# A change to a kernel

A Trainium2 kernel in raw Bass. Each change is traced through the code before it is run; then its result is given, and at the end why.

## The inputs

From the reference program:

~~~python
D_MODEL = 1024
BATCH = 1
SEQ = 512
DEPTH = 2
CHUNK = 64
N_META = 16
Q_BLOCK = 128
ROPE_THETA = 500000.0
NORM_EPS = 1e-6
POOL_WINDOWS = (2, 4, 8, 16)
POOL_GROUP = D_MODEL // 8
POOL_WIDTH = POOL_GROUP * len(POOL_WINDOWS)
DA_HEADS = 4
DA_DIM = 64
DA_VDIM = 2 * DA_DIM
DA_QK = DA_HEADS * 2 * DA_DIM
DA_WIDTH = DA_HEADS * DA_VDIM
DA_ROPE = DA_DIM // 4
DA_SUBLN_EPS = 1e-5
RW_HEAD = 64
RW_WIDTH = D_MODEL // 2
RW_HEADS = RW_WIDTH // RW_HEAD
RW_DECAY_LORA = 64
RW_A_LORA = 64
RW_GATE_LORA = 128
RW_SHIFT_WIDTH = 3 * RW_WIDTH + RW_DECAY_LORA + RW_A_LORA + RW_GATE_LORA
RW_SPLITS = (RW_WIDTH, 2 * RW_WIDTH, 3 * RW_WIDTH, 3 * RW_WIDTH + RW_DECAY_LORA,
             3 * RW_WIDTH + RW_DECAY_LORA + RW_A_LORA)
RW_GN_EPS = 64e-5
N_BRANCH = 3
BRANCH_WIDTH = 512
IN_PARTS = (POOL_WIDTH, DA_QK, DA_QK, DA_WIDTH, RW_SHIFT_WIDTH, N_BRANCH * D_MODEL)
IN_WIDTH = sum(IN_PARTS)
IN_SPLITS = tuple(int(s) for s in np.cumsum(IN_PARTS)[:-1])
D_FF = 2816
def setup_inputs(seed=0):
    out = dict(first_inputs(seed))
    for name, value in second_inputs(seed + 1).items():
        if name != "x":
            out[name + "_2"] = value
    return out
def setup_inputs(seed=0):
    import zlib
    import numpy as np
    out = dict(_drawn_inputs(seed))
    spreads = {}
    factors = {}
    for name, (base, spread) in spreads.items():
        noise = np.random.default_rng([zlib.crc32(name.encode()), seed]).standard_normal(out[name].shape)
        drawn = base * np.exp(spread * noise) if base else spread * noise
        out[name] = jnp.asarray(drawn.astype(out[name].dtype))
    for name, factor in factors.items():
        out[name] = (out[name] * factor).astype(out[name].dtype)
    return out
~~~

## The kernel

This version passes the check below. Parts that the changes do not touch are left out, as marked.

~~~python
import math
import numpy as np
import concourse.bass as bass
from concourse import mybir
from contextlib import ExitStack
F32 = mybir.dt.float32
F32R = mybir.dt.float32r
I32 = mybir.dt.int32
ALU = mybir.AluOpType
ACT = mybir.ActivationFunctionType
AX = mybir.AxisListType
MUL, ADD, SUB, MAX, MIN = ALU.mult, ALU.add, ALU.subtract, ALU.max, ALU.min
T = 528
# ... lines 14 to 19 left out
NB = 23
MINB = 8
def col_plan():
    at, n = {}, 0
    def add(name, w):
        nonlocal n
        at[name] = n
# ... lines 27 to 39 left out
    at, n = {}, 0
# ... lines 41 to 43 left out
        at[name] = (n, w)
# ... lines 45 to 47 left out
        at[name] = (m, w)
# ... lines 49 to 52 left out
    at, n = const_plan()
# ... lines 54 to 70 left out
    same = p // 64 == q // 64
# ... lines 72 to 76 left out
    S = np.zeros((128, T), np.float32)
# ... lines 78 to 103 left out
        self.sem, self.step, self.n, self.at, self.known = sem, step, 0, {}, False
    def done(self, key):
        self.n += self.step
        assert self.at.setdefault(key, self.n) == self.n, key
        return self.sem, self.step
# ... lines 109 to 113 left out
    def wait_ge(self, sem, value):
        if self.seen.get(sem.name, 0) < value:
            self.seen[sem.name] = value
            self.e.wait_ge(sem, value)
class Counting:
# ... lines 119 to 122 left out
    tensor_tensor_scan = preload_act_table_set = memset = reciprocal = activation = copy = sem_inc = op
# ... lines 124 to 130 left out
class Banks:
    def __init__(self, signals):
        self.s, self.at = signals, {}
# ... lines 134 to 136 left out
    def place(self, w, key, n=1, first=0):
# ... lines 138 to 142 left out
        self.await_empty(w, b, n)
        return b
    def await_empty(self, w, b, n=1):
        for x in range(b, b + n):
            if self.by[x]:
                name, key = self.by[x]
                w.wait_ge(*self.s[name][key])
    def emptied_by(self, b, n, name, key):
        for x in range(b, b + n):
            self.by[x] = (name, key)
class Slabs:
    def __init__(self):
        self.rows, self.index, self.n = [], {}, 0
    def restart(self):
        self.n = 0
    def use(self, key, pieces, ended, split=True, lo="lo_dve"):
# ... lines 159 to 164 left out
        assert self.index[key] == i
# ... lines 166 to 171 left out
NRING = 5
NHIGH = 4
SLAB = 1024
AHEAD = 3
# ... lines 176 to 182 stand in the diff
        o, w = self.cat[name]
        return self.K[:, o:o + w]
    def col(self, name, i=0, l=None):
        o = self.cols_at[name if l is None else (name, l)] + i
# ... lines 187 to 207 left out
def high_parts(k, e, w, upto):
    while k.hi_at < min(upto, len(k.slabs.rows)):
        i = k.hi_at
        k.hi_at += 1
        if k.slabs.rows[i][1]:
# ... lines 213 to 218 left out
            e.copy(k.highR[:, hs, 0:n], k.ring[:, i % NRING, 0:n]).then_inc(*k.s["hi"].done(i))
def low_parts(k, e, w, name, upto):
    while k.lo_at[name] < min(upto, len(k.slabs.rows)):
        i = k.lo_at[name]
        k.lo_at[name] += 1
        if k.slabs.rows[i][1] and k.slabs.rows[i][2] == name:
            n, hs = k.slabs.size(i), k.slabs.rows[i][4]
            w.wait_ge(*k.s["hi"][i])
            e.tensor_tensor(k.ringR[:, i % NRING, 0:n], k.ring[:, i % NRING, 0:n],
                            k.highR[:, hs, 0:n].bitcast(F32), SUB).then_inc(*k.s[name].done(i))
def mm(e, out, lhsT, rhs, start, stop):
    return e.matmul(out, lhsT, rhs, start=start, stop=stop, skip_group_check=True)
def mm3(e, out, w, x, start, stop):
    mm(e, out, w[0], x[0], start, False)
    mm(e, out, w[0], x[1], False, False)
    return mm(e, out, w[1], x[0], False, stop)
def project(k, e, w, m0, rhs, b, n=T, first=True, last=True):
    nk, ins = w[0].shape[1], None
# ... lines 237 to 241 left out
def project_two(k, e, w, slabs, rhs, made, at, n=T, cut=False):
    ins = [None, None]
    def product(i, q, hi):
# ... lines 245 to 247 left out
        ins[i] = mm3(e, k.PS[:, at[i] + hi, 0:ln], tuple(v[:, q, :] for v in k.views(slabs[i])[0]), rhs(q, a, ln),
                     q == 0, q == 7)
# ... lines 250 to 261 left out
    ins = None
    for hi, (a, ln) in enumerate(HALVES[n]):
        ins = mm(e, k.PS[:, b + hi, 0:ln], mat, src[:, a:a + ln], first, last)
    return ins
def rms_pe(k, e, w, st, dst, n, summed=True):
    s = k.s
    k.banks.await_empty(w, 0, 2)
# ... lines 269 to 303 left out
def normed_act(k, e, w, st, dst, key):
    for q in range(8):
        for name, cols in pieces(q):
            w.wait_ge(*k.s["rms_dve"][st, "scaled", name])
            e.copy(dst(q)[:, cols], k.H[:, q, cols]).then_inc(*k.s["part_act"].done(key + (name,)))
def normed_dve(k, e, w, q, high, key):
    for name, cols in pieces(q):
        w.wait_ge(*k.s["part_act"][key + (name,)])
        e.tensor_tensor(k.HR[:, q, cols], k.H[:, q, cols], high(q)[:, cols].bitcast(F32), SUB).then_inc(
            *k.s["part_dve"].done(key + (name,)))
def rms_dve(k, e, w, st, src, dst, rs, gname, l, low=None):
# ... lines 315 to 326 left out
        self.log, self.events, self.over, self.last_calls = [], [], False, 0
# ... lines 328 to 337 left out
def gate_pe(k, e, w, l, i):
# ... lines 339 to 345 left out
    for hi, (a, ln) in enumerate(HALVES[T - FIRST[l]]):
        k.banks.await_empty(w, 6 + hi)
# ... lines 348 to 394 left out
def fill_act(k, e, w, l, at):
    s, f = k.s, k.fill[l]
    slabs, events = f.log[at]
    while k.fill_at["act"] < events:
        what, i, hi = f.events[k.fill_at["act"]]
# ... lines 400 to 425 left out
def fill_dve(k, e, w, l, at):
    s, f = k.s, k.fill[l]
    low_parts(k, e, w, "lo_dve", f.log[at][0] + AHEAD - 1)
    while k.fill_at["dve"] < f.log[at][1]:
        what, g, hi = f.events[k.fill_at["dve"]]
# ... lines 431 to 450 left out
STEPS = [12, 4, 5, 6, 7, 0, 1, 2, 3, 8, 9, 10, 11, 13]
DECAY = -math.exp(-0.5)
def inputs_pe(k, e, w, l):
    s, banks = k.s, k.banks
    P, A, V = s["lin_pe"], s["lin_act"], s["lin_dve"]
# ... lines 456 to 475 left out
    slab = lambda i: k.slabs.use(("lin", l, i), [("w_in", (l,), 0, 8, (16 + STEPS[i]) * 128, 128)],
# ... lines 477 to 496 left out
    s, at = k.s, k.banks.at
    P, A, V = s["lin_pe"], s["lin_act"], s["lin_dve"]
# ... lines 499 to 537 left out
    s, at = k.s, k.banks.at
    P, A, V = s["lin_pe"], s["lin_act"], s["lin_dve"]
# ... lines 540 to 633 left out
def core_pe(k, e, w, l, fill):
    s, banks = k.s, k.banks
    P, V, A = s["core_pe"], s["core_dve"], s["core_act"]
# ... lines 637 to 639 left out
    for j, (t0, n) in enumerate(TILES):
# ... lines 641 to 655 left out
        def product(name, left, right, by):
# ... lines 657 to 730 left out
        for q in range(4):
            u = lambda part: lambda rows, g: U[1][rows, 4 * g + q, 64 * part:64 * part + 64]
            pq = lambda kind: lambda rows, g: k.bPQ[rows, 8 * g + 4 * kind + q, 0:cw]
            tok = lambda x: lambda rows, g: x[rows, q, 64 * g:64 * g + 64]
# ... lines 735 to 767 left out
    s, at = k.s, k.banks.at
    P, V, A = s["core_pe"], s["core_dve"], s["core_act"]
# ... lines 770 to 805 left out
    s, at = k.s, k.banks.at
    P, V, A = s["core_pe"], s["core_dve"], s["core_act"]
# ... lines 808 to 814 left out
        cut = lambda x: x[0:n, :, 0:cw]
# ... lines 816 to 925 left out
    s, at = k.s, k.banks.at
# ... lines 927 to 952 left out
def attention_pe(k, e, w, l, fill):
    s, banks = k.s, k.banks
    P, V, A = s["att_pe"], s["att_dve"], s["att_act"]
# ... lines 956 to 969 left out
    for half in range(2):
# ... lines 971 to 1002 left out
    def turned(u):
        j, h = UNITS[u]
        n = TILES[j][1]
        banks.await_empty(w, 4, 2)
        w.wait_ge(*V[l, "ab", u])
        for kt in range(j + 1):
            k0, kn = TILES[kt]
            out = k.PS[0:kn, 5, 0:n] if kt == 0 else k.PS[0:kn, 4, (kt - 1) * 128:(kt - 1) * 128 + n]
            ins = e.transpose(out, k.AB[u % 2][0:n, k0:k0 + kn], k.c("id")[0:n, 0:n])
        ins.then_inc(*P.done((l, "turned", u)))
# ... lines 1013 to 1040 left out
def attention_act(k, e, w, l, fill):
    s, at = k.s, k.banks.at
    P, V, A = s["att_pe"], s["att_dve"], s["att_act"]
# ... lines 1044 to 1050 left out
    for half in range(2):
# ... lines 1052 to 1060 left out
    def turned(u):
        j, h = UNITS[u]
        n = TILES[j][1]
        w.wait_ge(*P[l, "turned", u])
        ins = e.copy(k.AT[u % 2][0:16, 0, 0:n], k.PS[0:16, 5, 0:n])
        if j:
            ins = e.copy(k.AT[u % 2][:, 1:j + 1, 0:n], k.PS[:, 4, 0:128 * j].rearrange("p (a t) -> p a t", a=j))
        ins.then_inc(*A.done((l, "at", u)))
# ... lines 1069 to 1111 left out
    for it in range(3):
# ... lines 1113 to 1116 left out
def attention_dve(k, e, w, l, fill):
    s, at = k.s, k.banks.at
    P, V, A, G = s["att_pe"], s["att_dve"], s["att_act"], s["att_pool"]
# ... lines 1120 to 1123 left out
    for m in range(8):
        low_parts(k, e, w, "lo_dve", k.slabs.index["qk", l, m] + AHEAD)
        raw, rt = k.raw_qk[m % 2], k.rot_qk[m % 2]
# ... lines 1127 to 1139 left out
    for half in range(2):
# ... lines 1141 to 1200 left out
    for n, src in ((2, k.Rf), (1, k.BD)):
        for q in range(4):
            high, low = k.branch(n, q)
# ... lines 1204 to 1206 left out
def attention_pool(k, e, w, l, fill):
# ... lines 1208 to 1210 left out
    for m in range(8):
        raw = k.raw_qk[m % 2]
# ... lines 1213 to 1233 left out
def layer_dve(k, e, w, l):
    low = lambda q: normed_dve(k, e, w, q, lambda q: k.XR[:, q], (l, "h"))
    low_parts(k, e, w, "lo_dve", k.slabs.index["lin", l, 1] + 1)
    rms_dve(k, e, w, ("mix", l), lambda q: k.X[:, q], lambda q: k.H[:, q], k.rs, "norm_mix", l, low)
def merge_pe(k, e, w, l):
    s, banks = k.s, k.banks
# ... lines 1240 to 1250 left out
    slab = lambda m: k.slabs.use(("out", l, m), [("w_out", (l,), 0, 8, m * 128, 128)], ("out_pe", (l, m)))
    rhs = lambda q, a, ln: (k.MH[:, q, t0 + a:t0 + a + ln], k.MR[:, q, t0 + a:t0 + a + ln])
    first = [slab(0), slab(1)]
    at = [banks.place(w, ("out", l, m), 2) for m in range(2)]
# ... lines 1255 to 1290 left out
def merge_dve(k, e, w, l):
    s, at = k.s, k.banks.at
    own, n_own = slice(FIRST[l], T), T - FIRST[l]
    low_parts(k, e, w, "lo_dve", k.slabs.index["branch", l, 0, BRANCHES[0]] + AHEAD)
    for q in range(4):
        high, low = k.branch(0, q)
# ... lines 1297 to 1337 left out
    s, banks = k.s, k.banks
# ... lines 1339 to 1345 left out
    s, at = k.s, k.banks.at
# ... lines 1347 to 1373 left out
def ffn_pe(k, e, w, l):
    s, banks = k.s, k.banks
    rms_pe(k, e, w, ("ffn", l), lambda q: k.H[:, q], T)
    beside, rest = ada_steps(l)
    slab = lambda f, p: k.slabs.use(("up", l, f, p), [("ffn_up", (l,), 0, 8, (22 * p + f) * 128, 128)],
# ... lines 1379 to 1414 left out
    s, at = k.s, k.banks.at
    A = s["ffn_act"]
# ... lines 1417 to 1459 left out
def ffn_dve(k, e, w, l):
    s, at = k.s, k.banks.at
    V = s["ffn_dve"]
# ... lines 1463 to 1468 left out
    low = lambda q: normed_dve(k, e, w, q, lambda q: k.HH[:, q], (l, "f"))
# ... lines 1470 to 1472 left out
    def part(f):
        w.wait_ge(*s["part_act"][l, "hf", f])
        high, low = k.gated(f)
# ... lines 1476 to 1529 left out
    s, banks = k.s, k.banks
# ... lines 1531 to 1533 left out
        ins = colsum(k, e, k.c("one"), src(q), b, 512, q == 0, q == nt - 1)
# ... lines 1535 to 1559 left out
def ln_dve(k, e, w, st, src, dst, rs, nt, width, after=None):
    s, at = k.s, k.banks.at
    V = s["ln_dve"]
# ... lines 1563 to 1576 left out
    A = k.s["ln_act"]
# ... lines 1578 to 1587 left out
    V = k.s["ln_dve"]
# ... lines 1589 to 1595 left out
    V = k.s["ln_dve"]
# ... lines 1597 to 1610 left out
def mixer_pe(k, e, w):
    s, banks = k.s, k.banks
# ... lines 1613 to 1617 left out
    slab = lambda m: k.slabs.use(("in2", m), [("w_in_2", (0,), 0, 8, m * 128, 128)], ("in2_pe", m))
# ... lines 1619 to 1631 left out
    P, V, A = s["hgrn_pe"], s["hgrn_dve"], s["hgrn_act"]
# ... lines 1633 to 1701 left out
    banks.next = 4
# ... lines 1703 to 1711 left out
def out2_pe(k, e, w):
    s, banks = k.s, k.banks
# ... lines 1714 to 1723 left out
    def slab(half, x):
        ended = ("slab", x) if half == 0 and x < 3 else ("z", half, 3)
        return k.slabs.use(("out2", 4 * half + x), [("w_out_2", (0,), 2 * x, 2, 512 * half, 512)], ("out2_pe", ended))
    def product(b, x, i, wv):
# ... lines 1728 to 1755 left out
def mixer_act(k, e, w):
    s, at = k.s, k.banks.at
    A, V, P = s["hgrn_act"], s["hgrn_dve"], s["hgrn_pe"]
# ... lines 1759 to 1778 left out
        elif kind in (0, 3):
# ... lines 1780 to 1821 left out
    def high(q):
# ... lines 1823 to 1858 left out
    for part in range(2):
# ... lines 1860 to 1864 left out
def mixer_dve(k, e, w):
    s, at = k.s, k.banks.at
    A, V, P, C = s["hgrn_act"], s["hgrn_dve"], s["hgrn_pe"], s["conv_dve"]
# ... lines 1868 to 1912 left out
    def spans(lev):
# ... lines 1914 to 1923 left out
        e.tensor_tensor(to_queries, upper, ref, SUB).then_inc(*V.done(("level", lev, "d")))
# ... lines 1925 to 1953 left out
        elif kind in (1, 3):
# ... lines 1955 to 1968 left out
    for h in range(4):
        w.wait_ge(*P["scores", 7, h])
        e.tensor_tensor(k.WK[h].rearrange("p (c t) -> p c t", c=4), k.PS[:, 4 + h, :].rearrange("p (c t) -> p c t", c=4),
                        k.c("id").unsqueeze(1).broadcast_to([128, 4, 128]), MUL).then_inc(*V.done(("masked", 7, h)))
# ... lines 1973 to 1975 left out
    def state(c):
# ... lines 1977 to 1982 left out
        else:
# ... lines 1984 to 1986 left out
            e.tensor_tensor(new, cur, k.DEm[:, :, c - 1:c].broadcast_to([128, 4, 128]), MUL).then_inc(
# ... lines 1988 to 2015 left out
    def low(q):
        w.wait_ge(*s["part_act"]["mixed", q])
        e.tensor_tensor(k.lowm[q // 4][:, q % 4], (k.OO if q < 4 else k.QF)[:, q % 4], k.GHm[:, q].bitcast(F32),
                        SUB).then_inc(*s["part_dve"].done(("mixed", q)))
    def own(i):
# ... lines 2021 to 2023 left out
        e.scalar_tensor_tensor(out=k.z[i].rearrange("p (a t) -> p a t", a=2), in0=k.PS[:, b:b + 2, :], scalar=ALPHA,
                               in1=k.row["b_out"].rearrange("p (a t) -> p a t", a=2), op0=MUL, op1=ADD).then_inc(
# ... lines 2026 to 2032 left out
    w.wait_ge(*s["row_a"]["ln1_b"])
    e.tensor_tensor(k.row["b_out"], k.row["b_out"], k.row["g1"], MUL).then_inc(*s["row_dve"].done("bias"))
# ... lines 2035 to 2045 left out
    def add(half, i):
# ... lines 2047 to 2051 left out
        e.tensor_tensor(t, k.PS[:, 4 * half + i, :], k.row["g1"][:, cols], MUL).then_inc(*O.done(("z", half, i, "scaled")))
# ... lines 2053 to 2058 left out
    for i in range(5):
# ... lines 2060 to 2062 left out
        if i:
            w.wait_ge(*s["row_b"]["sh2"])
# ... lines 2065 to 2070 left out
def mixer_pool(k, e, w):
    s = k.s
    w.wait_ge(*s["row_dve"]["mod"])
    e.dma_start(k.modrow, k.adab[0:48, 0:128]).then_inc(*s["row_mod"].done("mod"))
    def fetch(name, signal):
        part = {"g1": 16, "sh2": 24, "sc2": 32, "g2": 40}
        if name in part:
            src = k.modrow[part[name]:part[name] + 8].rearrange("a b -> (a b)")
        else:
            src = k.rowsin[("b_out", "ln1_g", "ln1_b", "ln2_g", "ln2_b").index(name)]
        e.dma_start(k.row[name], src.unsqueeze(0).broadcast_to([128, 1024])).then_inc(*s[signal].done(name))
    w.wait_ge(*s["hgrn_pe"]["scores", 6])
    w.wait_ge(*s["row_mod"]["mod"])
    for name in ("g1", "b_out", "ln1_g", "ln1_b"):
# ... lines 2085 to 2097 stand in the diff
    return x.rearrange("p t g e -> p (t g e)")
def q2(x):
    return x.rearrange("p t g e -> p (t g) e")
def tiles4(x):
    return x.rearrange("p (t g) -> p t g", t=4)
class Chain:
    def __init__(self, w, signal, stage):
        self.w, self.steps, self.stage, self.n = w, signal, stage, 0
    def after(self):
        if self.n:
            self.w.wait_ge(*self.steps[self.stage, self.n])
        self.n += 1
        return self.steps.done((self.stage, self.n))
# ... lines 2111 to 2115 left out
def routing_pe(k, e, w):
    s, banks = k.s, k.banks
    rw = k.colr("router_w_2", 0, 128).rearrange("p (k e) -> p k e", k=8)
    banks.await_empty(w, 4)
    for i in range(4):
        b = 2 * (i % 2)
        banks.await_empty(w, b, 2)
# ... lines 2123 to 2126 left out
        ins.then_inc(*s["route_pe"].done(("turned", i)))
        banks.emptied_by(b, 1, "route_act", ("turned", i, 0))
        banks.emptied_by(b + 1, 1, "route_act", ("turned", i, 1))
        for q in range(8):
            w.wait_ge(*s["route_act"]["turned", i, q // 4])
            ins = mm(e, k.PS[:, 4, 16 * i:16 * i + 16], k.uT[i % 2][:, q], rw[:, q, :], q == 0, q == 7)
        ins.then_inc(*s["route_pe"].done(("router", i)))
    banks.emptied_by(4, 1, "route_act", "sigmoid")
    banks.await_empty(w, 5)
    w.wait_ge(*s["route_dve"]["select"])
    w.wait_ge(*s["load"]["cst2"])
    sel = q3(k.R[5])
    mm(e, k.PS[:, 5, 0:64], k.c("tri"), q1(k.R[5]), True, False)
    for i in range(4):
        ins = mm(e, k.PS[:, 5, 16 * i + 16:80].rearrange("p (t e) -> p t e", e=16), k.c("one"),
# ... lines 2142 to 2160 stand in the diff
        k.banks.emptied_by(b, 1, "moe_dve", (0, "rows", part))
def routing_act(k, e, w):
    s = k.s
    w.wait_ge(*s["route_pe"]["router", 3])
    k.both = False
    e.activation(q1(k.R[0]), k.PS[:, 4, 0:64], ACT.Sigmoid).then_inc(*s["route_act"].done("sigmoid"))
def routing_dve(k, e, w):
    s = k.s
    R = k.R
# ... lines 2170 to 2177 left out
    D = s["route_dve"]
# ... lines 2179 to 2182 left out
    pair, more, same = k.pairs
# ... lines 2184 to 2198 left out
    e.tensor_tensor(tiles4(gs), tiles4(best), gm.unsqueeze(2).broadcast_to([128, 4, 4]), ALU.is_ge).then_inc(*t)
# ... lines 2200 to 2203 left out
    w.wait_ge(*D[step.ends()])
    e.scalar_tensor_tensor(out=q2(sel), in0=q2(rank), scalar=1.5, in1=gs.unsqueeze(2).broadcast_to([128, 16, 4]),
                           op0=ALU.is_lt, op1=MUL).then_inc(*D.done("select"))
    step = Chain(w, D, "weight")
    total, over_, cs = k.r4[1], k.r4[2], R[9]
    w.wait_ge(*D["select"])
# ... lines 2210 to 2219 left out
    e.tensor_tensor(q3(cmb), q3(cmb), over_.unsqueeze(2).broadcast_to([128, 4, 16]), MUL).then_inc(*t)
    t = step.after()
    e.tensor_tensor(k.picked, k.turn, q1(cmb).unsqueeze(1).broadcast_to([128, 2, 64]), MUL).then_inc(*t)
# ... lines 2223 to 2226 left out
    w.wait_ge(*s["route_pe"]["slots"])
    e.tensor_tensor(k.over4, k.PS[:, 5, 64:80].unsqueeze(2).broadcast_to([128, 16, 4]),
                    four.unsqueeze(1).broadcast_to([128, 16, 4]), ALU.is_gt).then_inc(*step.after())
# ... lines 2230 to 2234 left out
    e.tensor_tensor(first, ci, blocks, SUB).then_inc(*t)
    e.tensor_scalar(k.ahead, ci, 0.0, None, ALU.is_le).then_inc(*step.on())
    w.wait_ge(*D[step.ends()])
# ... lines 2238 to 2240 left out
    e.tensor_reduce(k.eb0, k.ahead, AX.X, ADD).then_inc(*D.done("first"))
    step = Chain(w, D, "index")
    w.wait_ge(*D["slots"])
    t = step.after()
    w.wait_ge(*D["weight", 9])
    e.tensor_tensor(k.picked, k.turn, q1(slot).unsqueeze(1).broadcast_to([128, 2, 64]), MUL).then_inc(*t)
# ... lines 2247 to 2249 left out
    e.tensor_copy(k.eb[:, 0:1], k.eb0).then_inc(*D.done("first expert"))
# ... lines 2251 to 2253 left out
    e.tensor_tensor(k.hot, k.SL0[:, 0:4].unsqueeze(2).broadcast_to([128, 4, 128]),
                    places.unsqueeze(1).broadcast_to([128, 4, 128]), ALU.is_equal).then_inc(*t)
    w.wait_ge(*D[step.ends()])
    for i in range(4):
        e.scalar_tensor_tensor(out=k.hot[:, i], in0=places, scalar=k.SL0[:, 4 + i:5 + i], in1=k.hot[:, i],
                               op0=ALU.is_equal, op1=ADD).then_inc(*D.done("first slots" if i == 3 else ("first slots", i)))
    t = step.on()
    e.tensor_tensor(k.past, wide(k.SL, NB + 1), starts.unsqueeze(1).broadcast_to([128, 8, NB + 1]), ALU.is_ge).then_inc(*t)
    t = step.after()
    e.tensor_reduce(k.nth, k.past, AX.X, ADD).then_inc(*t)
    e.tensor_tensor(k.within, k.past[:, :, 0:NB], k.past[:, :, 1:NB + 1], SUB).then_inc(*step.on())
    t = step.after()
    e.scalar_tensor_tensor(out=k.nth, in0=k.nth, scalar=-128.0, in1=k.SL, op0=MUL, op1=ADD).then_inc(*t)
    e.tensor_tensor(k.what[:, :, 0:NB], k.within, wide(names, NB), MUL).then_inc(*step.on())
    e.tensor_tensor(k.what[:, :, NB:2 * NB], k.within, wide(k.CS, NB), MUL).then_inc(*step.on())
    w.wait_ge(*D[step.ends()])
    for n in range(2):
# ... lines 2271 to 2277 stand in the diff
    e.tensor_tensor(k.cmp3, ci.unsqueeze(1).broadcast_to([128, NB, 16]),
                    k.c("bi").unsqueeze(2).broadcast_to([128, NB, 16]), ALU.is_le).then_inc(*t)
    t = step.after()
    e.tensor_reduce(k.ebf, k.cmp3, AX.X, ADD).then_inc(*t)
    t = step.after()
    e.tensor_scalar(k.ebf, k.ebf, 15.0, None, MIN).then_inc(*t)
    w.wait_ge(*D[step.ends()])
# ... lines 2285 to 2299 stand in the diff
            raw, _, high = expert_slab(k, g)
# ... lines 2301 to 2306 stand in the diff
        if g < 12 * NB:
            raw, low, high = expert_slab(k, g)
            w.wait_ge(*k.s["moe_act"]["high", g])
            e.tensor_tensor(low, raw, high.bitcast(F32), SUB).then_inc(*k.s["moe_dve"].done(("low", g)))
def turn_pe(k, e, w, bk):
    for part in range(2):
# ... lines 2313 to 2317 left out
        ins.then_inc(*k.s["moe_pe"].done((bk, "rows", part)))
        k.banks.emptied_by(b, 1, "moe_dve", (bk, "rows", part))
# ... lines 2320 to 2322 left out
def turn_act(k, e, w, bk):
    for part in range(2):
        src, (high, low) = rows_of(k, bk, part)
        if bk >= 2:
            w.wait_ge(*k.s["moe_pe"]["slab", 12 * (bk - 2) + 7])
        w.wait_ge(*k.s["moe_pe"][bk, "rows", part])
        e.copy(high, src).then_inc(*k.s["moe_act"].done((bk, "rows", part)))
def turn_dve(k, e, w, bk):
    for part in range(2):
        src, (high, low) = rows_of(k, bk, part)
        w.wait_ge(*k.s["moe_act"][bk, "rows", part])
        e.tensor_tensor(low, src, high.bitcast(F32), SUB).then_inc(*k.s["moe_dve"].done((bk, "rows", part)))
def block_pe(k, e, w, bk):
    s, banks = k.s, k.banks
    P, V = s["moe_pe"], s["moe_dve"]
    x = k.UB[bk % 2]
    g = 12 * bk
    def slab(i):
        w.wait_ge(*V["low", g + i])
        raw, low, high = expert_slab(k, g + i)
        return [v.rearrange("p (k n) -> p k n", k=2) for v in (high, low)]
    b = banks.place(w, ("gate", bk))
    for i in range(4):
# ... lines 2346 to 2350 left out
        ins.then_inc(*P.done(("slab", g + i)))
# ... lines 2352 to 2354 left out
    def up(half, i):
        cols = slice(256 * half, 256 * half + 256)
        if i == 0:
            banks.place(w, ("up2", bk, half))
            banks.emptied_by(banks.at["up2", bk, half], 1, "moe_dve", (bk, "product", half))
        ws = slab(4 + i)
        for q in (2 * i, 2 * i + 1):
            ins = mm3(e, k.PS[:, banks.at["up2", bk, half], 0:256], (x[0][:, q, :], x[1][:, q, :]),
                      (ws[0][:, q % 2, cols], ws[1][:, q % 2, cols]), q == 0, q == 7)
        return ins
    def turn_product(half):
        b = banks.place(w, ("product", bk, half))
        w.wait_ge(*V[bk, "product", half])
        for i in range(2):
# ... lines 2369 to 2385 stand in the diff
    ins.then_inc(*P.done((bk, "first half")))
    for i in range(4):
        up(1, i).then_inc(*P.done(("slab", g + 4 + i)))
        if i == 1:
# ... lines 2390 to 2394 left out
def block_act(k, e, w, bk):
    s, at = k.s, k.banks.at
    P, V, A = s["moe_pe"], s["moe_dve"], s["moe_act"]
    g = 12 * bk
    def turned(half):
# ... lines 2400 to 2409 stand in the diff
    k.both = False
    e.activation(k.SI, k.PS[:, at["gate", bk], :], ACT.Silu).then_inc(*A.done((bk, "silu")))
    if bk + 1 < NB:
        turn_act(k, e, w, bk + 1)
    expert_high(k, e, w, g + 12, g + 13, g + 14)
    turned(0)
    expert_high(k, e, w, g + 15)
    turned(1)
    expert_high(k, e, w, g + 16, g + 17)
    w.wait_ge(*V[bk, "out"])
    e.dma_start(k.ys[128 * bk:128 * bk + 128, :], k.YB[bk % 2]).then_inc(*s[f"result{bk % 2}"].done(bk))
def block_dve(k, e, w, bk):
    s, at = k.s, k.banks.at
    P, V, A = s["moe_pe"], s["moe_dve"], s["moe_act"]
    g = 12 * bk
    def product(half):
        cols = slice(256 * half, 256 * half + 256)
        if bk:
            w.wait_ge(*P[bk - 1, "turned", 1])
        w.wait_ge(*A[bk, "silu"])
# ... lines 2430 to 2446 stand in the diff
def fetch_rows(k, e, w, bk):
    w.wait_ge(*k.s["moe_pe"][bk - 1, "rows", 1])
# ... lines 2449 to 2454 stand in the diff
    s = k.s
    at = e.value_load(k.eb[0:1, bk:bk + 1], min_val=0, max_val=15)
    for i in which:
        g = 12 * bk + i
        if g >= NRAW:
            w.wait_ge(*s["moe_pe"]["slab", g - NRAW])
        src = k.wmoe[i // 4, bass.ds(at, 1)].rearrange("a p n -> (a p) n")
        e.dma_start(expert_slab(k, g)[0], src[:, 1024 * (i % 4):1024 * (i % 4) + 1024]).then_inc(
            *s[f"expert{g % NRAW}"].done(g))
def fetch_sp(k, e, w, bk):
    fetch_slabs(k, e, w, bk, range(LEAD, 12))
    if bk + 1 < NB:
        fetch_slabs(k, e, w, bk + 1, range(LEAD))
def blocks(k, e, w, own, body, transfers=()):
    s = k.s
    for bk in range(MINB):
        body(k, e, w, bk)
    w.wait_ge(*s["route_dve"]["count"])
    used = e.value_load(k.nblk[0:1, 0:1], min_val=MINB, max_val=NB)
    def rest(bk):
        before = s[own].n if own else 0
# ... lines 2476 to 2490 left out
def blocks_sp(k, e, w):
    s = k.s
    w.wait_ge(*s["route_dve"]["first expert"])
    fetch_slabs(k, e, w, 0, range(12))
    w.wait_ge(*s["route_dve"]["experts"])
    fetch_slabs(k, e, w, 1, range(LEAD))
    for bk in range(1, MINB):
        fetch_sp(k, e, w, bk)
    w.wait_ge(*s["route_dve"]["count"])
    used = e.value_load(k.nblk[0:1, 0:1], min_val=MINB, max_val=NB)
    for bk in range(MINB, NB):
# ... lines 2502 to 2514 left out
        for half in range(2):
# ... lines 2516 to 2526 left out
    A = k.s["ln_act"]
# ... lines 2528 to 2537 left out
def combine_dve(k, e, w):
    s = k.s
    V = s["sum_dve"]
    w.wait_ge(*s["moe_dve"][NB - 1, "out"])
    e.tensor_scalar(k.unit, k.c("id"), ALPHA, None, MUL).then_inc(*V.done("unit"))
    w.wait_ge(*s["row_c"]["ln2_b"])
# ... lines 2544 to 2569 left out
def combine_pool(k, e, w):
    s = k.s
    for i in range(2):
        w.wait_ge(*s[f"result{i}"][NB - 2 + (NB - i) % 2])
    w.wait_ge(*s["moe_dve"][NB - 1, "out"])
# ... lines 2575 to 2581 left out
    at = 0
# ... lines 2583 to 2603 left out
        k.banks.lim = 6
# ... lines 2605 to 2608 left out
        k.banks.lim = 8
# ... lines 2610 to 2667 left out
def program_pool(k, e):
# ... lines 2669 to 2685 left out
    w.wait_ge(*s["route_dve"]["tokens"])
    blocks(k, e, w, None, block_pool)
    combine_pool(k, e, w)
def program_sp(k, e):
# ... lines 2690 to 2695 left out
    for i, row in enumerate(k.slabs.rows):
# ... lines 2697 to 2700 left out
        if i == k.slabs.index["in2", ORDER[0]] + 2:
            o = k.cat["hrs"][0]
            w.wait_ge(*s["rms_dve"]["final", "scaled", 7])
            e.dma_start(k.K[:, o:o + 1088 + NB], k.cst2).then_inc(*s["load"].done("cst2"))
# ... lines 2705 to 2708 left out
        if k.wts is not None:
            src = k.wts[off:off + 128 * n].rearrange("(p n) -> p n", n=n)
            e.dma_start(k.ring[:, i % NRING, 0:n], src).then_inc(*s[f"w{i % NRING}"].done(i))
# ... lines 2712 to 2714 left out
    k.weights = off
    blocks_sp(k, e, w)
    for i in range(4):
        for c in (slice(0, 512), slice(512, 1024)) if i == 3 else (slice(0, 1024),):
# ... lines 2719 to 2721 left out
SIGNALS = ("consts", "rms_pe", "rms_act", "rms_dve", "part_act", "part_dve", "hi", "lo_dve", "lo_pool", "gate_pe", "gate_act",
           "pool_pe", "pool_act", "pool_dve", "zero_pool", "lin_pe", "lin_act", "lin_dve",
           "core_pe", "core_act", "core_dve", "core_pool", "post_pe", "post_act",
           "post_dve", "att_pe", "att_act", "att_dve", "att_pool", "merge_pe", "merge_dve", "merge_pool", "out_pe",
           "out_dve", "up_pe", "down_pe", "down_dve", "ffn_act", "ffn_dve", "ffn_pool", "ada_pe", "ada_dve", "ln_pe",
           "ln_act", "ln_dve", "in2_pe", "in2_act", "in2_dve", "conv_dve", "hgrn_pe", "hgrn_act", "hgrn_dve",
# ... lines 2728 to 2734 stand in the diff
    k.cat, nk = const_plan()
    k.cols_at, ncol = col_plan()
    sbt = lambda name, n: ctx.enter_context(nc.sbuf_tensor(name, [128, n], F32))[:, :]
    k.COLS, k.K, k.MOD = sbt("COLS", ncol), sbt("CST", nk), sbt("MOD", 48)
    k.small, k.adab, stage = sbt("SMALL", 700), sbt("ADAB", 256), sbt("STAGE", 2 * T)
    k.stage = stage.rearrange("p (a t) -> p a t", a=2)
    k.zt = stage[:, 0:1024]
    k.idx = ctx.enter_context(nc.sbuf_tensor("IDXI", [128, 8], I32))[:, :]
    k.nblk = ctx.enter_context(nc.sbuf_tensor("NBI", [128, 1], I32))[:, :]
    k.tok = ctx.enter_context(nc.sbuf_tensor("TOKI", [128, NB], I32))[:, :]
    k.eb = ctx.enter_context(nc.sbuf_tensor("EBI", [128, NB], I32))[:, :]
    k.PS = ctx.enter_context(nc.psum_tensor("PS", [128, 8, 512], F32))[:, :, :]
    base = (nc.sbuf_base + 63) // 64 * 64
    nb = (NRING + NHIGH) * SLAB
    ctx.enter_context(nc.sbuf_tensor("MEM", [128, 16 * T + nb + 29600 + 16], F32))
    at = lambda name, kind, a, n: nc.alloc_sbuf_tensor_at(name, [128, n], kind, offset=base + 4 * a)[:, :]
    tiles = lambda x, n=8: x.rearrange("p (k t) -> p k t", k=n)
# ... lines 2752 to 2754 left out
    rg, ar = 16 * T, 16 * T + nb
    ring, A = at("RING", F32, rg, nb), at("ARENA", F32, ar, 29600)
    ringR, highR = at("RINGR", F32R, rg, NRING * SLAB), at("HIGHR", F32R, rg + NRING * SLAB, NHIGH * SLAB)
    parts = {name: at(name, F32R, ar + a, n) for name, (a, n) in ARENA_R.items()}
    k.ring = tiles(ring[:, 0:NRING * SLAB], NRING)
# ... lines 2760 to 2767 left out
    k.raw = [A[:, 26400 + 530 * i:26400 + 530 * i + 529] for i in range(2)]
# ... lines 2769 to 2771 left out
    def buf(n=512):
        nonlocal o
        o += n
        return A[:, o - n:o]
# ... lines 2776 to 2784 left out
        prior = None if i == 0 else (0, 0) if i == 1 else ((i - 2) // 2 + 1, (i - 2) % 2)
# ... lines 2786 to 2820 left out
    k.level = [(f4(), buf(1024)) for _ in range(3)]
    k.ST = [buf().rearrange("p (h v) -> p h v", h=4) for _ in range(2)]
    k.SQ = tiles(A[:, o - 2048:o], 4)
    k.QE, k.KE = tiles(k.Xf[:, 0:2048], 4), tiles(k.Xf[:, 2048:4096], 4)
    k.UHm = tiles(parts["UH"])
    k.WW2 = [A[:, o + 1024 * i:o + 1024 * i + 1024] for i in range(2)]
    k.WK = [buf(512) for _ in range(4)]
    k.RS = buf(512)
    k.GHm, k.lowm = tiles(parts["GH"]), [tiles(parts[x], 4) for x in ("OL", "QL")]
    wide = lambda a, n: [A[:, a + 1024 * i:a + 1024 * i + 1024] for i in range(n)]
    k.z, k.whole, k.junk = wide(6144, 4), wide(11264, 2), A[:, 15360:16384]
    k.half = [A[:, 10240 + 512 * i:10752 + 512 * i] for i in range(2)]
# ... lines 2833 to 2839 stand in the diff
    o = 0
    k.R = [buf(64).rearrange("p (t g e) -> p t g e", t=4, g=4) for _ in range(10)]
    k.r16, k.r4 = [buf(16) for _ in range(6)], [buf(4) for _ in range(3)]
    k.pairs = [buf(256).rearrange("p (n i j) -> p n i j", n=16, i=4) for _ in range(3)]
# ... lines 2844 to 2853 stand in the diff
    k.GG = ring[:, 0:1024]
    UBR = at("UBR", F32R, rg + 1024, 4096)
# ... lines 2856 to 2862 stand in the diff
    k.modrow = dram("modrow", [48, 128])
def start_over(k):
    for x in k.s.values():
        x.n = 0
# ... lines 2867 to 2870 left out
def build(nc, xin, cols, cst, cst2, wmoe, rows, outp):
    ctx = ExitStack()
    with ctx:
        k = Kernel()
        k.xin, k.cols, k.cst, k.cst2, k.wmoe, k.rowsin, k.outp, k.wts = xin, cols, cst, cst2, wmoe, rows, outp, None
# ... lines 2876 to 2878 left out
        k.slabs, k.banks = Slabs(), Banks(k.s)
        programs = (program_pe, program_act, program_dve, program_pool, program_sp)
        start_over(k)
        for run in programs:
# ... lines 2883 to 2888 left out
        for run, engine in zip(programs, (block.tensor, block.scalar, block.vector, block.gpsimd, block.sync)):
# ... lines 2890 to 2892 left out
    at, n = col_plan()
# ... lines 2894 to 2920 left out
def pack_weights(slabs, inp):
    parts = []
    for pieces in slabs:
        cut = []
# ... lines 2925 to 2935 left out
        parts.append(np.concatenate(cut, axis=1).reshape(-1))
# ... lines 2937 to 2957 left out
    rows = dr("rows", (5, 1024), "ExternalInput")
# ... lines 2959 to 2964 left out
~~~

## The check

Each version is built for the chip and then run in the instruction-level simulator with its race detector on. The run must end, and the outputs must be finite and agree with the reference within bounds. A version can fail by a data race, a semaphore race, a deadlock, NaN or inf, wrong values, a read of memory that it has not written, or a refusal by the build. The simulator fills memory that was never written with NaN and refuses most reads of bytes that still belong to an earlier tile.

## Change 1, to the kernel above

~~~diff
--- before.py
+++ after.py
@@ -176,7 +176,7 @@
 ARENA_R = {"ML": (6336, 8 * T), "MH": (13200, 8 * T), "FL": (0, NFF * T), "FH": (NFF * T, 18 * T),
            "UL": (22000, 2176), "PH": (4224, 2112), "BL": (0, 4224), "BH": (17424, 4224),
            "OL": (16504, 2048), "QL": (0, 2048), "GH": (2048, 4096), "HH": (29600 - 8 * T, 8 * T), "UH": (22648, 4096),
-           "WR": (5000, 24576)}
+           "HX": (3976, 1024), "WR": (5000, 24576)}
 class Kernel:
     kept = (T, 512)
     def c(self, name):
@@ -2085,13 +2085,10 @@
         fetch(name, "row_a")
     for name in ("sc2", "sh2"):
         fetch(name, "row_b")
+    fetch("g2", "row_d")
     for i in range(4):
         w.wait_ge(*s["ln_dve"]["mod2", "out", i])
         e.dma_start(k.ug[128 * i:128 * i + 128, :], k.u[i]).then_inc(*s["u_out"].done(i))
-    w.wait_ge(*s["moe_pe"][0, "rows", 1])
-    w.wait_ge(*s["u_out"][3])
-    for name in ("g2", "ln2_g", "ln2_b"):
-        fetch(name, "row_c")
 def q3(x):
     return x.rearrange("p t g e -> p t (g e)")
 def q1(x):
@@ -2142,19 +2139,22 @@
                  sel[:, i].unsqueeze(1).broadcast_to([128, 4 - i, 16]), False, i == 3)
     ins.then_inc(*s["route_pe"].done("slots"))
     banks.emptied_by(5, 1, "route_dve", "slots")
-    first_rows_pe(k, e, w)
-    banks.await_empty(w, 6)
-    for c in range(8):
-        w.wait_ge(*s["route_dve"]["place", c // 4])
-        ins = mm(e, k.PS[:, 6, 0:2 * NB], k.place[:, c], k.what[:, c], c == 0, c == 7)
-    ins.then_inc(*s["route_pe"].done("table"))
-    banks.emptied_by(6, 1, "route_dve", "weights")
-def first_rows_pe(k, e, w):
+    def table():
+        banks.await_empty(w, 6)
+        for c in range(8):
+            w.wait_ge(*s["route_dve"]["place", c // 4])
+            ins = mm(e, k.PS[:, 6, 0:2 * NB], k.place[:, c], k.what[:, c], c == 0, c == 7)
+        ins.then_inc(*s["route_pe"].done("table"))
+        banks.emptied_by(6, 1, "route_dve", "weights")
+    first_rows_pe(k, e, w, table)
+def first_rows_pe(k, e, w, table):
     w.wait_ge(*k.s["route_dve"]["first slots"])
     for part in range(2):
         b = k.banks.place(w, ("block rows", 0, part))
         for q in range(4):
             c = 512 * part + 128 * q
+            if part == 0 and q == 3:
+                table()
             for i in range(4):
                 ins = mm(e, k.PS[:, b, 128 * q:128 * q + 128], k.u[i][:, c:c + 128], k.hot[:, i], i == 0, i == 3)
         ins.then_inc(*k.s["moe_pe"].done((0, "rows", part)))
@@ -2271,7 +2271,11 @@
         c = slice(4 * n, 4 * n + 4)
         e.tensor_tensor(k.place[:, c], k.nth[:, c].unsqueeze(2).broadcast_to([128, 4, 128]),
                         places.unsqueeze(1).broadcast_to([128, 4, 128]), ALU.is_equal).then_inc(*D.done(("place", n)))
-    expert_low(k, e, w, 0, 1)
+    expert_low(k, e, w, 0)
+    w.wait_ge(*s["route_pe"]["table"])
+    e.tensor_copy(k.tok, k.PS[:, 6, 0:NB]).then_inc(*D.done("tokens"))
+    e.tensor_copy(k.WS, k.PS[:, 6, NB:2 * NB]).then_inc(*D.done("weights"))
+    expert_low(k, e, w, 1)
     w.wait_ge(*s["load"]["cst2"])
     step = Chain(w, D, "blocks")
     t = step.after()
@@ -2285,15 +2289,13 @@
     e.tensor_copy(k.eb[:, 1:NB], k.ebf[:, 1:NB]).then_inc(*D.done("experts"))
     expert_low(k, e, w, 2)
     turn_dve(k, e, w, 0)
-    w.wait_ge(*s["route_pe"]["table"])
-    e.tensor_copy(k.tok, k.PS[:, 6, 0:NB]).then_inc(*D.done("tokens"))
     e.tensor_copy(k.nblk, ci[:, 15:16]).then_inc(*D.done("count"))
-    e.tensor_copy(k.WS, k.PS[:, 6, NB:2 * NB]).then_inc(*D.done("weights"))
     e.tensor_copy(k.idx, k.SL).then_inc(*D.done("index"))
 NRAW = 16
 LEAD = 6
 def expert_slab(k, g):
-    return k.WL[:, g % NRAW], k.WR[:, g % NRAW], k.WR[:, NRAW + g % 12] if g % 12 < 8 else None
+    i = g % 12
+    return k.WL[:, g % NRAW], k.WR[:, g % NRAW], k.WR[:, NRAW + i] if i < 8 else k.HX[i - 10] if i >= 10 else None
 def expert_high(k, e, w, *which):
     for g in which:
         if g < 12 * NB:
@@ -2301,6 +2303,10 @@
             w.wait_ge(*k.s[f"expert{g % NRAW}"][g])
             if g >= 12:
                 w.wait_ge(*k.s["moe_pe"]["slab", g - 12])
+            elif g == 10:
+                w.wait_ge(*k.s["u_out"][3])
+            elif g == 11:
+                w.wait_ge(*k.s["route_pe"]["table"])
             e.copy(high, raw).then_inc(*k.s["moe_act"].done(("high", g)))
 def expert_low(k, e, w, *which):
     for g in which:
@@ -2369,17 +2375,24 @@
             q = 2 * half + i
             ins = e.transpose(k.PS[:, b, 128 * i:128 * i + 128], k.HB[:, 128 * q:128 * q + 128], k.c("id"))
         ins.then_inc(*P.done((bk, "turned", half)))
-        banks.emptied_by(b, 1, "moe_act", (bk, "turned", half))
+        banks.emptied_by(b, 1, "moe_dve" if half else "moe_act", (bk, "turned", half))
     def down(q):
         if q == 0:
             banks.place(w, ("down2", bk), 2)
             banks.emptied_by(banks.at["down2", bk], 2, "moe_dve", (bk, "out"))
-        w.wait_ge(*s["moe_act"][bk, "turned", q // 2])
-        w.wait_ge(*s[f"expert{(g + 8 + q) % NRAW}"][g + 8 + q])
-        wd = expert_slab(k, g + 8 + q)[0]
+        raw, low, high = expert_slab(k, g + 8 + q)
+        if q < 2:
+            w.wait_ge(*s["moe_act"][bk, "turned", 0])
+            w.wait_ge(*s[f"expert{(g + 8 + q) % NRAW}"][g + 8 + q])
+        else:
+            w.wait_ge(*V[bk, "turned", 1])
+            w.wait_ge(*V["low", g + 8 + q])
         for half in range(2):
-            ins = mm(e, k.PS[:, banks.at["down2", bk] + half, :], k.HT2[:, q, :], wd[:, 512 * half:512 * half + 512],
-                     q == 0, q == 3)
+            out, c = k.PS[:, banks.at["down2", bk] + half, :], slice(512 * half, 512 * half + 512)
+            if q < 2:
+                ins = mm(e, out, k.HT2[:, q, :], raw[:, c], q == 0, False)
+            else:
+                ins = mm3(e, out, (k.HTH[:, q - 2], k.HTL[:, q - 2]), (high[:, c], low[:, c]), False, q == 3)
         ins.then_inc(*P.done(("slab", g + 8 + q)))
     for i in range(4):
         ins = up(0, i)
@@ -2400,10 +2413,10 @@
         if bk:
             w.wait_ge(*P["slab", g - 1])
         w.wait_ge(*P[bk, "turned", half])
-        e.copy(k.HT2[:, 2 * half:2 * half + 2, :],
+        e.copy(k.HTH if half else k.HT2,
                k.PS[:, at["product", bk, half], 0:256].rearrange("p (k t) -> p k t", k=2)).then_inc(
             *A.done((bk, "turned", half)))
-    expert_high(k, e, w, g + 6, g + 7)
+    expert_high(k, e, w, g + 6, g + 7, g + 10, g + 11)
     if bk:
         w.wait_ge(*V[bk - 1, "product", 1])
     w.wait_ge(*P["slab", g + 3])
@@ -2430,17 +2443,25 @@
         w.wait_ge(*(P["slab", g + 7] if half else P[bk, "first half"]))
         e.tensor_tensor(k.HB[:, cols], k.PS[:, at["up2", bk, half], 0:256], k.SI[:, cols], MUL).then_inc(
             *V.done((bk, "product", half)))
-    expert_low(k, e, w, g + 6, g + 7)
+    def turned():
+        at_product = k.PS[:, at["product", bk, 1], 0:256].rearrange("p (k t) -> p k t", k=2)
+        if bk:
+            w.wait_ge(*P["slab", g - 1])
+        w.wait_ge(*A[bk, "turned", 1])
+        e.tensor_tensor(k.HTL, at_product, k.HTH.bitcast(F32), SUB).then_inc(*V.done((bk, "turned", 1)))
+    w.wait_ge(*s["row_d"]["g2"])
+    expert_low(k, e, w, g + 6, g + 7, g + 10, g + 11)
     if bk + 1 < NB:
         turn_dve(k, e, w, bk + 1)
     expert_low(k, e, w, g + 12)
     product(0)
     expert_low(k, e, w, g + 13)
     product(1)
-    expert_low(k, e, w, g + 14, g + 15, g + 16, g + 17)
+    expert_low(k, e, w, g + 14)
+    turned()
+    expert_low(k, e, w, g + 15, g + 16, g + 17)
     if bk >= 2:
         w.wait_ge(*s[f"result{bk % 2}"][bk - 2])
-    w.wait_ge(*s["row_c"]["ln2_b"])
     w.wait_ge(*P["slab", g + 11])
     e.scalar_tensor_tensor(out=two(k.YB[bk % 2]), in0=k.PS[:, at["down2", bk]:at["down2", bk] + 2, :],
                            scalar=k.WS[:, bk:bk + 1], in1=two(k.row["g2"]), op0=MUL, op1=MUL).then_inc(*V.done((bk, "out")))
@@ -2449,6 +2470,11 @@
     e.indirect_dma_start(k.GG, None, k.ug, bass.IndirectOffsetOnAxis(ap=k.tok[:, bk:bk + 1], axis=0)).then_inc(
         *k.s["rows"].done(bk))
 def block_pool(k, e, w, bk):
+    if bk == 2:
+        w.wait_ge(*k.s["u_out"][3])
+        for i, name in ((3, "ln2_g"), (4, "ln2_b")):
+            e.dma_start(k.row[name], k.rowsin[i].unsqueeze(0).broadcast_to([128, 1024])).then_inc(
+                *k.s["row_c"].done(name))
     if bk + 1 < NB:
         fetch_rows(k, e, w, bk + 1)
 def fetch_slabs(k, e, w, bk, which):
@@ -2728,7 +2754,7 @@
            "row_pe", "row_dve", "out2_pe", "out2_dve", "route_pe", "route_act", "route_dve", "moe_pe", "moe_act",
            "moe_dve", "sum_dve", "sum_pe")
 TRANSFERS = ("load", "one", "cols", "x0", "x1", "x2", "x3", "gate_out0", "gate_out1", "regate0", "regate1", "regate2", "zero_results", "kept",
-             "reload", "row_mod", "row_a", "row_b", "row_c", "u_out", "gather0", "gather1", "gather2", "gather3",
+             "reload", "row_mod", "row_a", "row_b", "row_c", "row_d", "u_out", "gather0", "gather1", "gather2", "gather3",
              "rows", "result0", "result1", "out",
              *(f"expert{i}" for i in range(NRAW)), "w0", "w1", "w2", "w3", "w4")
 def memory(nc, ctx, k):
@@ -2833,7 +2859,7 @@
     k.uT = [tiles(A[:, 13312 + 1024 * i:14336 + 1024 * i]) for i in range(2)]
     k.x1, k.u = [[x[:, 1024 * i:1024 * i + 1024] for i in range(4)] for x in (k.Xf, k.Hf)]
     k.row = dict(zip(("g1", "b_out", "ln1_g", "ln1_b", "sc2", "sh2"), wide(18552, 6)))
-    k.row.update(zip(("g2", "ln2_g", "ln2_b"), k.u))
+    k.row.update(zip(("g2", "ln2_g", "ln2_b"), [stage[:, 0:1024], *k.u]))
     parts_of = ("first", "second", "sum", "mean", "var", "dev")
     k.stat = lambda st, name, i: k.small[:, 64 + 24 * ("ln1", "mod2", "ln2").index(st) + 6 * i + parts_of.index(name):][:, 0:1]
     k.NBm, k.LB, k.DEm = k.small[:, 610:620], tiles(k.small[:, 620:640], 5), tiles(k.small[:, 0:16], 4)
@@ -2844,10 +2870,10 @@
     k.turn, k.picked, k.over4 = tiles(buf(128), 2), tiles(buf(128), 2), tiles(buf(64), 16)
     k.CS, k.SL, k.nth, k.WS = buf(8), buf(8), buf(8), buf(NB)
     k.past, k.within = tiles(buf(8 * NB + 8)), tiles(buf(8 * NB))
-    k.what, k.place = tiles(buf(16 * NB)), tiles(buf(1024))
+    k.what, k.place = tiles(buf(16 * NB)), tiles(A[:, 3976:5000])
     k.cmp3, k.ebf = tiles(buf(NB * 16), NB), buf(NB)
     k.ahead, k.eb0, k.SL0, k.hot = buf(16), buf(1), buf(8), tiles(buf(), 4)
-    assert o <= 5000
+    assert o <= 3976
     k.WL, k.WR = tiles(A[:, 5000:5000 + 1024 * NRAW], NRAW), tiles(parts["WR"], NRAW + 8)
     k.GB = [(k.WL[:, 2 * i], k.WL[:, 2 * i + 1]) for i in range(4)]
     k.YB = [ring[:, 5120 + 1024 * i:6144 + 1024 * i] for i in range(2)]
@@ -2856,7 +2882,9 @@
     k.UB = [[tiles(UBR[:, 2048 * i + 1024 * x:2048 * i + 1024 * x + 1024]) for x in range(2)] for i in range(2)]
     k.HB, k.SI = ring[:, 7168:7680], ring[:, 8704:9216]
     k.unit = k.SI[:, 0:128]
-    k.HT2 = tiles(ring[:, 7680:8192], 4)
+    k.HT2 = tiles(ring[:, 7680:7936], 2)
+    k.HTH, k.HTL = [tiles(at(name, F32R, rg + a, 256), 2) for name, a in (("HTH", 7936), ("HTL", 8192))]
+    k.HX = [at("HXH", F32R, 8 * T + 3072, 1024), parts["HX"]]
     dram = lambda name, shape: nc.dram_tensor(name, shape, F32).ap()
     k.gates, k.xkeep = dram("gates", [48, 128, T]), dram("xkeep", [128, 8 * T])
     k.ug, k.ys = dram("ug", [512, 1024]), dram("ys", [NB * 128, 1024])
~~~

### Trace

1. Hunks in order.
 - ARENA_R gains HX, arena words 3976..5000.
 - mixer_pool fetches g2 on "row_d" before the u stores; its waits on moe_pe (0,"rows",1) and u_out[3], and the row_c fetches, go.
 - The table matmuls (bank 6) become `table()`, run inside first_rows_pe at part 0, q 3.
 - routing_dve copies tok and WS earlier, between lows 0 and 1.
 - expert_slab gives slabs 10 and 11 a high buffer, HX; expert_high gets waits for g 10 and 11.
 - block_pe's down uses mm3 for q 2, 3; the product bank of half 1 is emptied by DVE.
 - block_act writes HTH for half 1 and makes highs g+10, g+11; block_dve adds `turned()`, those lows and the row_d wait.
 - block_pool(2) loads ln2_g and ln2_b.
 - "row_d" is added; g2 moves to STAGE, ln2_g and ln2_b to u[0] and u[1]; place moves to A[3976:5000]; HT2 halves; HTH, HTL and HX are new.

2. Does `assert o <= 3976` hold? R 640, r16 96, r4 12, pairs 768: 1516. turn, picked, over4: 320, so 1836. CS, SL, nth, WS: 24 + 23, so 1883. past 192, within 184: 2259. what 368: 2627. cmp3 368, ebf 23: 3018. ahead 16, eb0 1, SL0 8, hot 512: 3555. It holds, and place at 3976..5000 meets WR at 5000 exactly.

3. HX[1] is place's memory. The last reader of place is the table product; `elif g == 11: w.wait_ge(*k.s["route_pe"]["table"])` precedes the copy. For g = 23 and later, slab g-12 is awaited, which is the last matmul on the old high. That closes.

4. HX[0] is at 8T + 3072, which with `k.u` cut from Hf is u[3], provided Hf begins at 8T (that line is left out). Its readers include the fourth u_out store and the first-rows matmuls. For PE, turn_act(0) waits moe_pe[0,"rows",1]; its call is left out, but DVE's turn_dve(0) in routing needs its result before block_dve(0), so ACT must make it before block_act(0) can progress through lows. No fault shows here.

5. Can the new highs deadlock? For bk = 1, g = 12: high 22 waits expert slot 6, whose load waits slab 6; high 23 waits slab 7; both wait slabs 10 and 11 of block 0. Block 0's PE work needs only ACT and DVE work of block 0. ACT enters block 1 after V[0,"out"], itself after slab 11. In the last block, g+12 and beyond fail `g < 12 * NB`. No cycle.

6. Half 1: PE turns HB and signals (bk,"turned",1). ACT copies to HTH after slab g-1, so the old HTH has been read. DVE waits A[bk,"turned",1], which serializes its read of the same PSUM bank behind ACT's, then writes HTL and signals. PE's q 2 waits V[bk,"turned",1], implying HTH also, and V["low", g+10]. DVE's preceding low g+14 needs ACT's high g+14, issued before turned(0). This closes. One PSUM input per DVE instruction is legal.

7. Ring map in MoE: GG 0..1024, UB 1024..5120, YB 5120..7168, HB 7168..7680, HT2 7680..7936, HTH 7936..8192, HTL 8192..8448, SI 8704..9216. No overlap, and NRING + NHIGH = 9 slabs gives 9216. HT2 now takes two tiles and is indexed only by q 0, 1. The three products of mm3 are high·high, high·low and low·high; start is False for q 2, and the group opened at q 0 in each bank. Slabs 8 and 9 stay raw.

8. Table inside part 0: it waits "place", which DVE issues before expert_low(0). DVE then waits "table", while PE needs nothing later from DVE. The lines of `place` that choose a bank are left out, so whether a block-rows bank could be 6 is not shown.

9. g2 in STAGE: `k.zt = stage[:, 0:1024]` shares the bytes. The users of zt and their waits are left out. The row_d wait in block_dve orders the first read of g2 after its load. The earlier users cannot be judged.

10. ln2_g, ln2_b overwrite u[0] and u[1] in block_pool(2). By then Pool has passed fetch_rows(1), which waits moe_pe[0,"rows",1], and it waits u_out[3] itself. All readers are finished. The combine waits row_c "ln2_b". That closes.

11. The removed block also held `w.wait_ge(*s["u_out"][3])` for Pool. What else relied on it? u_out signals `e.dma_start(k.ug[128 * i:128 * i + 128, :], k.u[i])`, which writes DRAM ug. Its reader is `e.indirect_dma_start(k.GG, None, k.ug, ...)` in fetch_rows. Before the change Pool passed u_out[3] in mixer_pool, ahead of all gathers.

12. Pool after the change: mixer_pool issues the four stores and returns. Then `w.wait_ge(*s["route_dve"]["tokens"])`, then block_pool(0): bk is not 2, so fetch_rows(1) runs. It waits moe_pe[0,"rows",1] and issues the gather. The wait on u_out[3] comes only at bk == 2, after the gathers for blocks 1 and 2.

13. Do the two waits imply u_out[3] through another engine? "tokens" follows the table product, which follows place and the routing arithmetic. (0,"rows",1) follows PE reads of k.u in SBUF, hot and the table. None of the printed lines on those paths waits for u_out. The only other printed waiter, ACT's high 10, is in block_act(0), after turn_act(0), and neither Pool wait depends on it.

14. Does sharing the Pool queue order the store and the gather? The Trainium skill's DMA page says that two DMAs through one engine or queue are not ordered for a later read of what an earlier one writes; the completion semaphore must be awaited first. So the gather of block 1 reads ug with the four stores unordered. In time the stores likely land long before, hence values would probably be right; the race detector, though, looks for the missing order. Some lines of program_pool are left out and could hold another wait, but the wait written afresh at bk == 2 suggests that none precedes.

15. Weighing: the space, the split product, both HX overlays and the signal cycles close. STAGE and bank 6 stay open for lack of lines. The lost order between the u_out stores and the first gather from ug follows from printed code on every schedule. Forecast: a data race on ug in DRAM.

Verdict before the run: it fails with a data race (chance of passing: 30 in 100).

### Result

The version failed with a data race.

~~~text
RaceCondition: Single-core race (core 0)
READ(ug) without proper synchronization with prior op WRITE(ug) that updates s_u_out to 16, but this READ only waited on s_u_out >= 0. Both are SDMA packets (numbered per (queue, engine) ring, over the whole run, in the order their producers registered them): prior is packets on SWDGE queue 0 (qPoolDynamic) engines 0,1,2,3,4,5,6,7,8,9,10,11,12,13,14,15 (#23 on engine 0); current is packet #27 on SWDGE queue 0 (qPoolDynamic) engine 0: same ring (engine 0), but no packet from #23 up to (not including) #27 carries DMB, and a bit on the later packet itself orders nothing before it. Remedy: DMB on  [cut]
Prior Instruction I-33799 :  PL DMACopy wait:S[s_ln_dve]>=33 out=[dt.float32@ug_set:[[1024, 128], [1, 1024]]] in=[dt.float32@H_50_set:[[4224, 128], [1, 1024]]] queue=qPoolDynamic mode=Copy oob_is_err=True cce_op=AluOpType.bypass single_packet=False ant_dge_precooked=False  update:S[s_u_out]+=16
Current Instruction I-33810 :  PL DMACopy out=[dt.float32@RING_53_set:[[9216, 128], [1, 1024]]] in=[dt.float32@ug_set:[[1024, 512], [1, 1024]], dt.int32@TOKI_set+1:[[23, 128], [1, 1]], R[Pool_last_index_33808]] queue=qPoolDynamic mode=Copy oob_is_err=True cce_op=AluOpType.bypass single_packet=False ant_dge_precooked=False  update:S[s_rows]+=16
~~~

## Trying a fix

Steps 11, 12 and 14 already found this: WRITE(ug) is I-33799, packets from #23; READ(ug) is gather I-33810, packet #27, with s_u_out waited only to 0. The remedy text is cut. Pool needs u_out[3] before its first gather, in block_pool(0).

~~~diff
--- before.py
+++ after.py
@@ -2471,6 +2471,7 @@
         *k.s["rows"].done(bk))
 def block_pool(k, e, w, bk):
+    if bk == 0:
+        w.wait_ge(*k.s["u_out"][3])
     if bk == 2:
-        w.wait_ge(*k.s["u_out"][3])
         for i, name in ((3, "ln2_g"), (4, "ln2_b")):
             e.dma_start(k.row[name], k.rowsin[i].unsqueeze(0).broadcast_to([128, 1024])).then_inc(
~~~

Pool now waits for all four stores before fetch_rows(1), so every gather from ug follows them. The loads of ln2_g and ln2_b at bk 2 stay behind that wait. The stores wait on nothing that comes after them on Pool, so no cycle arises. The remaining risk is a fault the race hid: earlier users of STAGE, or bank 6 during the table product, both likely sound but resting on left-out lines. Chance of passing: 77 in 100.

The patched version passed the check.

The run confirms that waiting for the fourth store before the first gather removes the race, and that no second fault shows in the simulator; the patched version was not run on a chip. The patch cures the fault and keeps the change whole. The end of `mixer_pool` would be another place for the wait. STAGE and bank 6 were not tested alone.

## Why change 1 failed

The rule that decides the case is from the Trainium skill's DMA page: a shared queue or ring does not make an earlier DMA's write visible to a later DMA's read; the completion semaphore does. Before the change the deleted wait on `u_out` in `mixer_pool` stood between the stores to `ug` and every gather from it. By that page a chip could gather stale rows too (not run), though the time between the DMAs makes that seem unlikely.

The trace in hindsight. The forecast was right, and steps 11, 12 and 14 decided it. Step 5 is false: "Block 0's PE work needs only ACT and DVE work of block 0". `down` waits on `expert8` and `expert9`, which SP loads, and DVE reaches `product(0)` only after `turn_dve(k, e, w, bk + 1)`, which needs block 1's rows, gathered by Pool. Its finding of no cycle stands, since the patched version passes. Step 4 leaned on the omitted Hf placement, and on the omitted `turn_act` call, as did step 13. Steps 12 and 14 leaned on omitted lines of `program_pool`, so step 15's "follows from printed code on every schedule" says too much. The pass settles, in the simulator, the doubts left on bank 6 (step 8) and STAGE (step 9), which the patched version keeps. "In time the stores likely land" in step 14 is a guess, not run.

To carry over. When a block of prefetches is moved or removed, list each wait inside it and find every later DMA or engine instruction that relied on it, above all a DMA's read of what an earlier DMA wrote, whether or not the two share a queue.
